# A change to a kernel

A Trainium2 kernel in Tile. Each change is traced through the code before it is run; then its result is given, and at the end why.

## The inputs

From the reference program:

~~~python
D_MODEL = 1024
BATCH = 1
SEQ = 512
DEPTH = 1
CHUNK = 64
Q_BLOCK = 128
EPS = 1e-6
D_MIX = D_MODEL
M_HEADS = 4
M_WIDTH = D_MIX // 2
M_HEAD_DIM = M_WIDTH // M_HEADS
CONV_WIDTH = 4
A_HEADS = 4
A_WIDTH = D_MIX - M_WIDTH
A_HEAD_DIM = A_WIDTH // A_HEADS
A_QK_DIM = A_HEAD_DIM // 2
IN_SIZES = (2 * M_WIDTH, M_WIDTH, M_WIDTH, M_HEADS, M_HEADS, A_WIDTH, A_WIDTH, A_WIDTH)
IN_COLS = sum(IN_SIZES)
IN_SPLITS = tuple(int(s) for s in np.cumsum(IN_SIZES)[:-1])
N_GROUPS = 4
EXPERTS_PER_GROUP = 8
N_EXPERTS = N_GROUPS * EXPERTS_PER_GROUP
TOP_K = 2
D_EXPERT = D_MODEL // 2
MOE_BLOCK = 256
PLE_DIM = 256
MIX_WIDTH = D_MODEL
POOL_WIDTH = MIX_WIDTH // 2
POOL_WINDOWS = (2, 4, 8, 16)
N_POOL_GROUPS = len(POOL_WINDOWS)
POOL_GROUP = POOL_WIDTH // N_POOL_GROUPS
HEAD_DIM = 64
ATTN_WIDTH = MIX_WIDTH - POOL_WIDTH
N_Q_HEADS = ATTN_WIDTH // HEAD_DIM
N_KV_HEADS = 2
GQA_GROUP = N_Q_HEADS // N_KV_HEADS
KV_WIDTH = N_KV_HEADS * HEAD_DIM
WINDOW = 128
BLOCK = 128
def setup_inputs(seed=0):
    out = dict(first_inputs(seed))
    for name, value in second_inputs(seed + 1).items():
        if name != "x":
            out[name + "_2"] = value
    return out
def setup_inputs(seed=0):
    import zlib
    import numpy as np
    out = dict(_drawn_inputs(seed))
    spreads = {}
    factors = {'norm1_w': 2.843,
     'b_igate': 64.0,
     'conv_b': 4.494,
     'm_norm_w': 3.349,
     'q_norm_w': 5.755,
     'k_norm_w': 4.75,
     'lambda_q1': 5.272,
     'a_norm_w': 3.881,
     'norm2_w': 3.847,
     'b_group': 6.177,
     'b_expert': 4.472,
     'attn_sinks_2': 200.0,
     'ln1_b_2': 2.889,
     'ln2_b_2': 3.154,
     'b_ple_gate_2': 8.0}
    for name, (base, spread) in spreads.items():
        noise = np.random.default_rng([zlib.crc32(name.encode()), seed]).standard_normal(out[name].shape)
        drawn = base * np.exp(spread * noise) if base else spread * noise
        out[name] = __import__('jax').numpy.asarray(drawn.astype(out[name].dtype))
    for name, factor in factors.items():
        out[name] = (out[name] * factor).astype(out[name].dtype)
    return out
~~~

## The kernel

This version passes the check below. Parts that the changes do not touch are left out, as marked.

~~~python
import math
from contextlib import ExitStack
import concourse.bass as bass
import concourse.tile as tile
from concourse import mybir
from concourse._compat import with_exitstack
F32 = mybir.dt.float32
F32R = mybir.dt.float32r
I32 = mybir.dt.int32
U32 = mybir.dt.uint32
AF = mybir.ActivationFunctionType
ALU = mybir.AluOpType
AX = mybir.AxisListType
PSUM = bass.MemoryType.PSUM
S, D = 512, 1024
NT = 4
EPS = 1e-6
BIG = 1e30
WB = 2112
LAMBDA_INIT = 0.8 - 0.6 * math.exp(0.0)
@with_exitstack
def hybrid_moe_block(ctx: ExitStack, tc: tile.TileContext, A, out):
    nc = tc.nc
    V, P, T, G = nc.vector, nc.scalar, nc.tensor, nc.gpsimd
    def bcast(ap, n, offset=0):
        return bass.AP(tensor=ap.tensor, offset=ap.offset + offset, ap=[[0, 128], [1, n]])
    const = ctx.enter_context(tc.tile_pool(name="const", bufs=1))
    small = ctx.enter_context(tc.tile_pool(name="small", bufs=4))
    big = ctx.enter_context(tc.tile_pool(name="big", bufs=3))
    psp = ctx.enter_context(tc.tile_pool(name="psp", bufs=2, space=PSUM))
    slots = ctx.enter_context(tc.tile_pool(name="slots", bufs=1, side="right"))
    NSLOT = 11
    RO = (10, 0, 1, 2, 4, 3, 5, 6, 7, 8, 9)
    def slot(i, dt=F32):
        return slots.tile([128, WB], dt, name=f"slot{i}", tag=f"s{i}")
    cur = {"raw": (0, 1), "hi": (2, 3), "lo": (4, 5), "n": 0}
    NPS = {"mm": 3, "sc": 2, "pt": 2, "po": 1}
    def bank(tag, shape=(128, 512)):
        return psp.tile(list(shape), F32, name=f"ps_{tag}", tag=tag, bufs=NPS[tag])
    def big_tile(shape, dt, name):
        return big.tile(shape, dt, name=name, tag="b16", bufs=3)
    def wload(parts, nk, n):
        raw = slot(cur["raw"][cur["n"] % 2])
        rv = raw[:, :nk * n].rearrange("p (k n) -> p k n", k=nk)
        o = 0
        for src, c, *ks in parts:
            if ks:
                nc.sync.dma_start(rv[:, ks[0]:ks[1]], src)
            else:
                nc.sync.dma_start(rv[:, :, o:o + c], src)
                o += c
        return rv
    def wsplit(rv, nk, n):
        hi = slot(cur["hi"][cur["n"] % 2], F32R)
        lo = slot(cur["lo"][cur["n"] % 2], F32R)
        cur["n"] += 1
        hv = hi[:, :nk * n].rearrange("p (k n) -> p k n", k=nk)
        lv = lo[:, :nk * n].rearrange("p (k n) -> p k n", k=nk)
        for h in range(2):
            s = slice(nk // 2 * h, nk // 2 * (h + 1))
            P.activation(hv[:, s], rv[:, s], AF.Copy)
            V.tensor_tensor(lv[:, s], rv[:, s], hv.bitcast(F32)[:, s], op=ALU.subtract)
        return hv, lv
    def wblock(parts, nk=8, n=256):
        return wsplit(wload(parts, nk, n), nk, n)
    def mm3(ps, lh, ll, rh, rl, first=True, last=True):
        seq = list(zip(lh, rh)) + list(zip(lh, rl)) + list(zip(ll, rh))
        for i, (a, b) in enumerate(seq):
            T.matmul(ps, a, b, start=first and i == 0, stop=last and i == len(seq) - 1)
    def rsqrt(dst, xh, n):
        t = small.tile([128, n], I32, name=f"rsi{n}")
        V.tensor_scalar(t, xh.bitcast(I32), 1, None, op0=ALU.logical_shift_right)
        y = small.tile([128, n], F32, name=f"rsy{n}")
        V.tensor_scalar(y.bitcast(I32), t, -1.0, 1593268703.0, op0=ALU.mult, op1=ALU.add)
        a = small.tile([128, n], F32, name=f"rsa{n}")
# ... lines 76 to 82 left out
    def run_all(*gens):
        gens = [iter(g) for g in gens]
        while gens:
            gens = [g for g in gens if next(g, StopIteration) is not StopIteration]
    x_in = A["x"].rearrange("o (t p) d -> p (o t) d", p=128)
    w_in = A["w_in"].rearrange("o (k p) n -> p (o k) n", p=128)
    es1 = ExitStack()
    pA = es1.enter_context(tc.tile_pool(name="pA", bufs=1))
    esx = ExitStack()
    px = esx.enter_context(tc.tile_pool(name="px", bufs=2))
    xts = []
    n1row = px.tile([128, D], F32, name="n1row", bufs=1)
    for t in range(NT):
        xt = px.tile([128, D], F32, name="xt", bufs=4)
        nc.sync.dma_start(xt, x_in[:, t])
        xts.append(xt)
        if t == 0:
            nc.scalar.dma_start(n1row, bcast(A["norm1_w"], D))
    def wi(c0, n):
        return [(w_in[:, :, c0:c0 + n], n)]
    C_MV, C_MO, C_G, C_AQ, C_AK, C_AV = 1024, 1536, 2048, 2056, 2568, 3080
    jp = const.tile([128, 128], I32)
    G.iota(jp, pattern=[[1, 128]], base=0, channel_multiplier=-1)
    ident = const.tile([128, 128], F32)
# ... lines 107 to 111 left out
    def half_ms(ss, n, eps):
        ms = small.tile([128, 1], F32, name="ms")
        V.tensor_scalar(ms, ss, 0.5 / n, 0.5 * eps, op0=ALU.mult, op1=ALU.add)
        return ms
    def turn(src, t, dh, dl, nch=8, c0=0):
        for j in range(0, nch, 4):
            pt = bank("pt", (128, 4, 128))
            for c in range(4):
                T.transpose(pt[:, c], src[:, (j + c) * 128:(j + c + 1) * 128], ident)
            ts = slice(t * 128, (t + 1) * 128)
            P.activation(dh[:, c0 + j:c0 + j + 4, ts], pt, AF.Copy)
            V.tensor_tensor(dl[:, c0 + j:c0 + j + 4, ts], pt, dh.bitcast(F32)[:, c0 + j:c0 + j + 4, ts], op=ALU.subtract)
    for t in range(NT):
        xn = px.tile([128, D], F32, name="xn")
        ss = small.tile([128, 1], F32, name="ss")
        P.activation(xn, xts[t], AF.Square, accum_out=ss)
        rs = small.tile([128, 1], F32, name="rs")
# ... lines 129 to 134 left out
    wk = es1.enter_context(tc.tile_pool(name="wk", bufs=2, reuse_waits="tile"))
    tri_incl = pA.tile([128, 128], F32)
    V.tensor_scalar(tri_incl, jp, 0.0, None, op0=ALU.is_ge)
    tri_strict = const.tile([128, 128], F32)
    V.tensor_scalar(tri_strict, jp, 0.0, None, op0=ALU.is_gt)
    ones = const.tile([128, 128], F32)
    V.memset(ones, 1.0)
    maskadd = pA.tile([128, 128], F32)
    V.tensor_scalar(maskadd, jp, 0.0, -BIG, op0=ALU.is_lt, op1=ALU.mult)
    NR = 56
    vrow = pA.tile([NR, 128], F32)
    VC = {}
# ... lines 147 to 157 left out
    cols = const.tile([128, NR], F32)
    def col(nm, i=0):
        c = VC[nm] + i
        return cols[:, c:c + 1]
    lam4 = pA.tile([128, 4, 64], F32)
    for i, nm in enumerate(("lambda_q1", "lambda_k1", "lambda_q2", "lambda_k2")):
        G.dma_start(lam4[:, i], bcast(A[nm], 64))
    gb = pA.tile([128, 8], F32)
    G.dma_start(gb[:, 0:4], bcast(A["b_igate"], 4))
    G.dma_start(gb[:, 4:8], bcast(A["b_fgate"], 4))
    mnw = pA.tile([128, 128], F32)
    G.dma_start(mnw, bcast(A["m_norm_w"], 128))
    anw = pA.tile([128, 128], F32)
# ... lines 171 to 174 left out
    neglam = const.tile([128, 1], F32)
    le = small.tile([128, 2], F32, name="le")
    lj = small.tile([128, 64], F32, name="lj")
# ... lines 178 to 180 left out
    lx = small.tile([128, 2], F32, name="lx")
    P.activation(lx, le, AF.Exp)
    V.scalar_tensor_tensor(neglam, lx[:, 1:2], LAMBDA_INIT, lx[:, 0:1], op0=ALU.subtract, op1=ALU.subtract)
    wqk = const.tile([128, 1], F32)
    V.scalar_tensor_tensor(wqk, col("q_norm_w"), 0.125, col("k_norm_w"), op0=ALU.mult, op1=ALU.mult)
    V.tensor_scalar(anw, anw, 1.0 - LAMBDA_INIT, None, op0=ALU.mult)
    def tok_proj(w, t, ncol, c0=0):
        hi, lo = w
        ps = bank("mm")
        ts = slice(t * 128, (t + 1) * 128)
        mm3(ps[:, :ncol], [hTh[:, k, ts] for k in range(8)], [hTl[:, k, ts] for k in range(8)],
            [hi[:, k, c0:c0 + ncol] for k in range(8)], [lo[:, k, c0:c0 + ncol] for k in range(8)])
        return ps
    def feat_proj(w, c0):
        hi, lo = w
        ps = bank("mm")
        mm3(ps, [hi[:, k, c0:c0 + 128] for k in range(8)], [lo[:, k, c0:c0 + 128] for k in range(8)],
            [hTh[:, k] for k in range(8)], [hTl[:, k] for k in range(8)])
        return ps
    mv1 = slot(10)[:, :NT * 4 * 129].rearrange("p (t h d) -> p t h d", t=NT, h=4)
    gpre = pA.tile([128, NT, 8], F32)
    V.memset(mv1[:, :, :, 128:129], 1.0)
# ... lines 203 to 205 left out
    def qk_slab(hd, i):
        if hd not in qks:
            qks[hd] = slot(6 + hd)
        return qks[hd][:, i * S:(i + 1) * S]
    def hm_slab(chunk, i):
        pr = (chunk // 2 + 2) % 4
        if pr not in hms:
            hms[pr] = slot(6 + pr, F32R)
        j = 2 * (chunk % 2) + i
        return hms[pr][:, j * S:(j + 1) * S]
    def qk_units(c0, b, is_k, blk=None):
        blk = blk or wblock(wi(c0 + 256 * b, 256))
        qn = []
        for t in range(NT):
            ps = tok_proj(blk, t, 256)
            sq = wk.tile([128, 256], F32, name="sq")
            P.activation(sq, ps[:, :256], AF.Square)
            q = wk.tile([128, 4, 64], F32, name="qn", bufs=5)
            P.activation(q, ps[:, :256].rearrange("p (g d) -> p g d", g=4), AF.Copy)
            ss = small.tile([128, 4], F32, name="qss")
            V.tensor_reduce(ss, sq.rearrange("p (g d) -> p g d", g=4), axis=AX.X, op=ALU.add)
            ms = small.tile([128, 4], F32, name="qms")
            V.tensor_scalar(ms, ss, 0.5 / 64, 0.5 * EPS, op0=ALU.mult, op1=ALU.add)
            rs = small.tile([128, 4], F32, name="qrs")
            rsqrt(rs, ms, 4)
            G.tensor_tensor(q, q, rs[:, :, None].to_broadcast([128, 4, 64]), op=ALU.mult)
            qn.append(q)
            yield
        for h in range(2):
            hd = 2 * b + h
# ... lines 236 to 246 left out
            else:
                aqT[hd] = qk_slab(hd, 0)
                P.activation(aqT[hd], ptf, AF.Copy)
        yield
    def copy_units(c0, b, dst):
        blk = wblock(wi(c0 + 256 * b, 256))
        for t in range(NT):
            ps = tok_proj(blk, t, 256)
            dst(t, b, ps[:, :256])
            yield
    def av_dst(t, b, ps):
        P.activation(av[:, t, 256 * b:256 * b + 256], ps, AF.Copy)
    def mv_dst(t, b, ps):
        P.activation(mv1[:, t, 2 * b:2 * b + 2, :128], ps.rearrange("p (h d) -> p h d", h=2), AF.Copy)
    def mo_units(b):
        n = 256 if b == 0 else 264
        blk = wblock(wi(C_MO + 256 * b, n), n=n)
        for t in range(NT):
            ps = tok_proj(blk, t, n)
            th = wk.tile([128, 256], F32, name="sq")
            P.activation(th, ps[:, :256], AF.Tanh, scale=0.5)
            if b:
                V.tensor_tensor(gpre[:, t], ps[:, 256:264], gb, op=ALU.add)
            V.tensor_scalar(tsg[:, t, 256 * b:256 * b + 256], th, 1.0, None, op0=ALU.add)
            yield
    def diff_units(h):
        po = bank("po", (128, NT, 128))
        r0s = small.tile([128, NT], F32, name="r0s")
        for t in range(NT):
            L = (t + 1) * 128
            ts = slice(t * 128, t * 128 + 128)
            nm = small.tile([128, 2], F32, name="nm")
            sm = small.tile([128, 2], F32, name="sm")
            p = []
            for c in range(2):
# ... lines 282 to 287 left out
                pc = wk.tile([128, S], F32, name=f"p{c}")
                P.activation(pc[:, :L], sc[:, :L], AF.Exp, bias=nm[:, c:c + 1], accum_out=sm[:, c:c + 1])
                p.append(pc)
            yield
            rr = small.tile([128, 2], F32, name="rr")
            V.reciprocal(rr, sm)
            V.tensor_copy(r0s[:, t:t + 1], rr[:, 0:1])
            cc = small.tile([128, 1], F32, name="cc")
# ... lines 296 to 300 left out
            aT = wk.tile([128, 4, 128], F32, name="aT")
# ... lines 302 to 304 left out
        o = wk.tile([128, NT, 128], F32, name="oh")
        V.tensor_tensor(o, po, r0s[:, :, None].to_broadcast([128, NT, 128]), op=ALU.mult)
        yield
        norm_turn(o, anw, EPS, 4 + h)
        yield
    def norm_turn(o, wrow, eps, chunk):
        sq = wk.tile([128, NT, 128], F32, name="nsq", bufs=1)
        P.activation(sq, o, AF.Square)
        ss = small.tile([128, NT], F32, name="qss")
        V.tensor_reduce(ss, sq, axis=AX.X, op=ALU.add)
        ms = small.tile([128, NT], F32, name="qms")
        V.tensor_scalar(ms, ss, 0.5 / 128, 0.5 * eps, op0=ALU.mult, op1=ALU.add)
        rs = small.tile([128, NT], F32, name="qrs")
# ... lines 318 to 327 left out
    gcol = pA.tile([128, NT, 4], F32)
    em = pA.tile([128, NT, 4], F32)
    mrow_d = tc.dram_tile([4, S], F32, name="mrow_d")
    def gates():
        gi = gpre[:, :, 0:4]
        gf = gpre[:, :, 4:8]
        gt = pA.tile([128, 6, NT, 4], F32, name="gt")
        P.activation(gt[:, 0], gf, AF.Abs)
        P.activation(gt[:, 1], gt[:, 0], AF.Exp, scale=-1.0)
        P.activation(gt[:, 2], gt[:, 1], AF.Ln, bias=1.0)
        V.tensor_scalar(gt[:, 3], gf, 0.0, None, op0=ALU.min)
        V.tensor_tensor(gt[:, 3], gt[:, 3], gt[:, 2], op=ALU.subtract)
        pF = bank("sc", (128, NT, 4))
# ... lines 341 to 348 left out
        grow = wk.tile([4, S], F32, name="p0")
        V.tensor_copy(grow, pg)
        Mrow = wk.tile([4, S], F32, name="p1")
# ... lines 352 to 359 left out
    def mlstm_proj_units(h):
        blk = wblock([(w_in[:, :, h * 128:(h + 1) * 128], 128), (w_in[:, :, 512 + h * 128:512 + (h + 1) * 128], 128)])
        for i in range(2):
            ps = feat_proj(blk, 128 * i)
            ch = 4 * i + h
            y = wk.tile([128, S], F32, name=f"mqk{i}", bufs=2)
# ... lines 366 to 370 left out
            th = wk.tile([128, S], F32, name="cth", bufs=1)
            P.activation(th, y, AF.Tanh, scale=0.5)
            V.scalar_tensor_tensor(y, th, 1.0, y, op0=ALU.add, op1=ALU.mult)
            mqk[h, i] = y
            yield
    def mlstm_units(h):
        q, k = mqk[h, 0], mqk[h, 1]
        MB = wk.tile([128, S], F32, name="MB", bufs=2)
        nc.sync.dma_start(MB, bass.AP(tensor=mrow_d.tensor, offset=mrow_d.offset + h * S, ap=[[0, 128], [1, S]]))
        V.tensor_scalar(MB, MB, -1.0, None, op0=ALU.mult)
        dm = wk.tile([128, 4, 128], F32, name="dm", bufs=1)
        V.tensor_tensor(dm, MB.rearrange("p (a b) -> p a b", a=4),
                        maskadd[:, None, :].to_broadcast([128, 4, 128]), op=ALU.add)
        PT = []
        for j in range(NT):
            n = S - 128 * j
            d = wk.tile([128, n], F32, name=f"D{j}", bufs=1)
# ... lines 388 to 392 left out
            V.scalar_tensor_tensor(d, ps[:, :n], 0.25 * 128.0 ** -0.5, d, op0=ALU.mult, op1=ALU.mult)
            PT.append(d)
            yield
        o = wk.tile([128, NT, 128], F32, name="oh")
        for t in range(NT):
# ... lines 398 to 400 left out
            da = small.tile([128, 1], F32, name="da")
            V.tensor_scalar(da, pn[:, 128:129], -1.0, em[:, t, h:h + 1], op0=ALU.mult, op1=ALU.max)
            V.tensor_scalar(da, pn[:, 128:129], da, None, op0=ALU.max)
            rd = small.tile([128, 1], F32, name="rd")
# ... lines 405 to 407 left out
            if t % 2:
                yield
        norm_turn(o, mnw, 4 * EPS, h)
        yield
    run_all(qk_units(C_AQ, 0, False, blk0))
    run_all(qk_units(C_AK, 0, True))
    run_all(copy_units(C_AV, 0, av_dst))
    run_all(diff_units(0), qk_units(C_AQ, 1, False))
    run_all(diff_units(1), qk_units(C_AK, 1, True))
    run_all(copy_units(C_AV, 1, av_dst))
    run_all(diff_units(2), mo_units(1))
    gates()
    run_all(diff_units(3), mo_units(0))
    run_all(copy_units(C_MV, 0, mv_dst))
    run_all(copy_units(C_MV, 1, mv_dst))
    run_all(mlstm_proj_units(0))
    run_all(mlstm_units(0), mlstm_proj_units(1))
    run_all(mlstm_units(1), mlstm_proj_units(2))
    w_out = A["w_out"].rearrange("o (k p) n -> p (o k) n", p=128)
    x1 = big_tile([128, NT, D], F32, "x1")
    def wo_tile(w, ws, ks, t, c0, n):
        ps = bank("mm")
        ts = slice(t * 128, (t + 1) * 128)
        mm3(ps[:, :n], [hmTh[k][:, ts] for k in ks], [hmTl[k][:, ts] for k in ks],
            [w[0][:, i, ws:ws + n] for i in range(len(ks))], [w[1][:, i, ws:ws + n] for i in range(len(ks))])
        xs = x1[:, t, c0:c0 + n]
        V.tensor_tensor(xs, ps[:, :n], xs, op=ALU.add)
    def woA_units():
        for b in range(4):
            w = wblock([(w_out[:, 4:8, 256 * b:256 * b + 256], 256, 0, 4), (w_out[:, 0:2, 256 * b:256 * b + 256], 256, 4, 6)],
                       nk=6, n=256)
            for t in range(NT):
                wo_tile(w, 0, (4, 5, 6, 7, 0, 1), t, 256 * b, 256)
                yield
    run_all(mlstm_units(2), mlstm_proj_units(3))
    nc.sync.dma_start(x1, x_in)
    run_all(mlstm_units(3), woA_units())
    woB = wblock([(w_out[:, 2:4], D)], nk=2, n=D)
    es1.close()
    wg_d = A["w_gate"].rearrange("o e (k p) n -> (o e) p k n", p=128)
    wu_d = A["w_up"].rearrange("o e (k p) n -> (o e) p k n", p=128)
    wd_d = A["w_down"].rearrange("o e (k p) n -> (o e) p k n", p=128)
    chunk_src = []
    for pr in range(16):
        for src in (wg_d, wu_d):
            for kh in range(2):
                for e in (2 * pr, 2 * pr + 1):
                    chunk_src.append(src[e, :, 4 * kh:4 * kh + 4, :])
        for nh in range(2):
            for e in (2 * pr, 2 * pr + 1):
                chunk_src.append(wd_d[e, :, :, 512 * nh:512 * nh + 512])
    chunks = []
    ring = []
    P_PLE = 9
    cap = [12 * P_PLE + NSLOT - 3]
    def next_slot(what, dt=F32):
        ring.append(what)
        return slot(RO[(len(ring) - 1) % NSLOT], dt)
    def load_chunks(at):
        while len(chunks) < min(cap[0], len(chunk_src)) and (len(ring) < NSLOT or ring[-NSLOT] < at):
            c = next_slot(len(chunks))[:, :2048].rearrange("p (k n) -> p k n", k=4)
            nc.sync.dma_start(c, chunk_src[len(chunks)])
            chunks.append(c)
    es_rt = ExitStack()
    prt = es_rt.enter_context(tc.tile_pool(name="prt", bufs=1, reuse_waits="tile"))
    es2 = ExitStack()
    pR = es2.enter_context(tc.tile_pool(name="pR", bufs=2, reuse_waits="tile"))
    wr = prt.tile([128, 8, 36], F32, name="wr")
    G.dma_start(wr[:, :, 0:4], A["w_group"].rearrange("o (k p) n -> p (o k) n", p=128))
    G.dma_start(wr[:, :, 4:36], A["w_expert"].rearrange("o (k p) n -> p (o k) n", p=128))
    rb = prt.tile([128, 36], F32, name="rb")
    G.dma_start(rb[:, 0:4], bcast(A["b_group"], 4))
    G.dma_start(rb[:, 4:36], bcast(A["b_expert"], 32))
    pin = prt.tile([128, NT, 256], F32, name="pin")
    G.dma_start(pin, A["p_2"].rearrange("a b (t p) c -> p (a b t) c", p=128))
    praw = prt.tile([128, 2, D], F32, name="praw")
    G.dma_start(praw, A["w_ple_2"].rearrange("o (k p) n -> p (o k) n", p=128))
    for k in range(8):
        V.tensor_scalar(wr[:, k], wr[:, k], col("norm2_w", k), None, op0=ALU.mult)
    ioti = pR.tile([128, 256], I32, name="ioti", bufs=1)
    G.iota(ioti, pattern=[[1, 256]], base=0, channel_multiplier=0)
    io256 = prt.tile([128, 256], F32, name="io256")
    G.tensor_copy(io256, ioti)
    iogi = pR.tile([128, 4, 8], I32, name="iogi", bufs=1)
    G.iota(iogi, pattern=[[1, 4], [0, 8]], base=0, channel_multiplier=0)
    iog = prt.tile([128, 32], F32, name="iog")
    G.tensor_copy(iog, iogi.rearrange("p a b -> p (a b)"))
    lg = prt.tile([128, NT, 40], F32, name="lg")
    G.memset(lg, -3.0e38)
    g8 = prt.tile([128, NT, 8], F32, name="g8")
    e8 = prt.tile([128, NT, 8], F32, name="e8")
    ef = prt.tile([128, NT, 2], F32, name="ef")
    oh = prt.tile([128, NT, 2, 32], F32, name="oh_e")
    tot = prt.tile([128, NT, 32], F32, name="tot")
    rk = prt.tile([128, NT, 2], F32, name="rk")
    slotn = prt.tile([128, NT, 2], F32, name="slotn")
    wt = prt.tile([128, NT, 2], F32, name="wt")
    h2h = big_tile([128, NT, D], F32R, "h2h")
    h2l = big_tile([128, NT, D], F32R, "h2l")
    def one_hot(oh_, sl, t, n):
        o = prt.tile([128, 256], F32, name="o1", bufs=2)
        V.tensor_scalar(o[:, :n], io256[:, :n], sl[:, t, 0:1], None, op0=ALU.is_equal)
        V.scalar_tensor_tensor(oh_[:, t, :n], io256[:, :n], sl[:, t, 1:2], o[:, :n], op0=ALU.is_equal, op1=ALU.add)
    def group_hot():
        return prt.tile([128, NT, 256], F32R, name="ohp", bufs=1)
    def route_tile(t):
        xr = x1[:, t]
        s2 = small.tile([128, 2], F32, name="s2")
        for j in range(2):
            sq = pR.tile([128, 512], F32, name="sq2")
            P.activation(sq, xr[:, 512 * j:512 * j + 512], AF.Square, accum_out=s2[:, j:j + 1])
        hT = pR.tile([128, 8, 128], F32, name="h2T")
# ... lines 520 to 524 left out
        ss = small.tile([128, 1], F32, name="ss")
        V.tensor_tensor(ss, s2[:, 0:1], s2[:, 1:2], op=ALU.add)
        rs = small.tile([128, 1], F32, name="rs")
# ... lines 528 to 534 left out
        gix = small.tile([128, 8], U32, name="gix")
        V.max_index(gix, g8[:, t], lg[:, t, 0:8])
        gf_ = small.tile([128, 1], F32, name="gixf")
        V.tensor_copy(gf_, gix[:, 0:1])
        el = small.tile([128, 32], F32, name="el")
# ... lines 540 to 542 left out
        eix = small.tile([128, 8], U32, name="eix")
# ... lines 544 to 551 left out
        oj = small.tile([128, 2, 32], F32, name="oj")
        V.tensor_tensor(oj, oh[:, t], pc[:, None, :].to_broadcast([128, 2, 32]), op=ALU.mult)
        V.tensor_reduce(rk[:, t], oj, axis=AX.X, op=ALU.add)
        far = small.tile([128, 2], F32, name="far")
        V.tensor_scalar(far, rk[:, t], 64.0, -65536.0, op0=ALU.is_ge, op1=ALU.mult)
        near = small.tile([128, 2], F32, name="near")
# ... lines 558 to 561 left out
        if t < NT - 1:
            h2 = pR.tile([128, D], F32, name="h2", bufs=1)
# ... lines 564 to 569 left out
    hot0 = group_hot()
    load_chunks(0)
    for t in range(NT):
        wo_tile(woB, 0, (2, 3), t, 0, 512)
        wo_tile(woB, 512, (2, 3), t, 512, 512)
        route_tile(t)
    es2.close()
    es3 = ExitStack()
    mp = es3.enter_context(tc.tile_pool(name="mp", bufs=2, reuse_waits="tile"))
    def evict_x(xT, j, ps, nb, n):
        if (j // nb) % 2:
            w = cols[:, VC["norm2_w"] + j:VC["norm2_w"] + j + nb, None]
            V.tensor_tensor(xT[:, j:j + nb, :n], ps, w.to_broadcast([128, nb, n]), op=ALU.mult)
        else:
            for c in range(nb):
                P.activation(xT[:, j + c, :n], ps[:, c], AF.Copy, scale=col("norm2_w", j + c))
    def dispatch(oh_, n, by_tile=False):
        xT = mp.tile([128, 8, 256], F32, name="xT", bufs=1)
        nb = 512 // n
        def part(ps, j, c, t):
            ds_ = slice((j + c) * 128, (j + c) * 128 + 128)
            for i, hh in enumerate((h2h, h2l)):
                T.matmul(ps[:, c], hh[:, t, ds_], oh_[:, t, :n],
                         start=i == 0 and t == 0 and (c == 0 or not by_tile), stop=i == 1 and t == NT - 1,
                         skip_group_check=by_tile)
        if by_tile:
            pss = [bank(b, (128, nb, n)) for b in ("mm", "mm", "mm", "po")]
            for t in range(NT):
                for j in range(4):
                    for c in range(nb):
                        part(pss[j], nb * j, c, t)
            for j in range(4):
                evict_x(xT, nb * j, pss[j], nb, n)
            return xT
        for j in range(0, 8, nb):
            ps = bank("pt", (128, nb, n))
            for c in range(nb):
                for t in range(NT):
                    part(ps, j, c, t)
            evict_x(xT, j, ps, nb, n)
        return xT
    def turn_hot(oh_, c0, n):
        pt = bank("pt", (128, NT, 128))
        for t in range(NT):
            T.transpose(pt[:n, t], oh_.bitcast(F32)[:, t, c0:c0 + n], ident)
        oT = mp.tile([128, NT, 128], F32R, name="oT", bufs=2)
        P.activation(oT[:n], pt[:n], AF.Copy)
        return oT
    def expert_rows(xT, c0, n, hot, wsrc):
        ne = n // 64
        gu = []
        for m in range(2):
            ps = bank("mm")
            for kh in range(2):
                for k in range(4):
                    for e in range(ne):
                        T.matmul(ps[64 * e:64 * e + 64], xT[:, 4 * kh + k, c0 + 64 * e:c0 + 64 * e + 64],
                                 wsrc(m, kh, e, k),
                                 start=kh == 0 and k == 0, stop=kh == 1 and k == 3, skip_group_check=True)
            gu.append(ps)
        oT, ws = hot()
        sl = mp.tile([128, 512], F32, name="sl", bufs=1)
        P.activation(sl[:n], gu[0][:n], AF.Silu)
        V.tensor_tensor(sl[:n], sl[:n], gu[1][:n], op=ALU.mult)
        pt = bank("pt", (128, 4, 128))
        for c in range(4):
            T.transpose(pt[:, c, :n], sl[:n, c * 128:(c + 1) * 128], ident[:n, :n])
        hT = mp.tile([128, 4, 128], F32, name="hT", bufs=1)
        P.activation(hT[:, :, :n], pt[:, :, :n], AF.Copy)
        for nh in range(2):
            ps = bank("mm")
            for k in range(4):
                for e in range(ne):
                    T.matmul(ps[64 * e:64 * e + 64], hT[:, k, 64 * e:64 * e + 64], wsrc(2, nh, e, k),
                             start=k == 0, stop=k == 3, skip_group_check=True)
            yh = mp.tile([128, 512], F32R, name="yh", bufs=2)
            yl = mp.tile([128, 512], F32R, name="yl", bufs=2)
            P.activation(yh[:n], ps[:n], AF.Copy, scale=ws[:n])
            V.scalar_tensor_tensor(yl[:n], ps[:n], ws[:n], yh.bitcast(F32)[:n], op0=ALU.mult, op1=ALU.subtract)
            for t in range(NT):
                pc = bank("sc")
                T.matmul(pc, oT[:n, t], yh[:n], start=True, stop=False)
                T.matmul(pc, oT[:n, t], yl[:n], start=False, stop=True)
                xs = x1[:, t, 512 * nh:512 * nh + 512]
                V.tensor_tensor(xs, pc, xs, op=ALU.add)
    xT = dispatch(hot0, 256, by_tile=True)
    gw = prt.tile([128, NT, 8], F32, name="gw")
    for t in range(NT):
        V.tensor_scalar(gw[:, t, 0:1], g8[:, t, 0:1], -1.0, None, op0=ALU.mult)
        P.activation(gw[:, t, 4:8], lg[:, t, 0:4], AF.Exp, bias=gw[:, t, 0:1], accum_out=gw[:, t, 1:2])
    V.tensor_tensor(gw[:, :, 2:3], e8[:, :, 1:2], e8[:, :, 0:1], op=ALU.subtract)
    P.activation(gw[:, :, 2:3], gw[:, :, 2:3], AF.Exp)
    V.scalar_tensor_tensor(gw[:, :, 3:4], gw[:, :, 2:3], 1.0, gw[:, :, 1:2], op0=ALU.add, op1=ALU.mult)
    V.reciprocal(wt[:, :, 0:1], gw[:, :, 3:4])
    V.tensor_tensor(wt[:, :, 1:2], wt[:, :, 0:1], gw[:, :, 2:3], op=ALU.mult)
    wd = prt.tile([128, NT, 2, 32], F32, name="wd")
    V.tensor_tensor(wd, oh, wt[:, :, :, None].to_broadcast([128, NT, 2, 32]), op=ALU.mult)
    V.tensor_tensor(wd[:, :, 0], wd[:, :, 0], wd[:, :, 1], op=ALU.add)
    wds = prt.tile([128, NT, 32, 2], F32R, name="wds")
    V.tensor_copy(wds[:, :, :, 0], wd[:, :, 0])
    V.tensor_tensor(wds[:, :, :, 1], wd[:, :, 0], wds.bitcast(F32)[:, :, :, 0], op=ALU.subtract)
    def slot_weights(oh_, c0, pr):
        pw = bank("po", (128, 4))
        for t in range(NT):
            T.matmul(pw, oh_[:, t, c0:c0 + 128], wds[:, t, 2 * pr:2 * pr + 2].rearrange("p e i -> p (e i)"),
                     start=t == 0, stop=t == NT - 1)
        ws = mp.tile([128, 1], F32, name="ws", bufs=3)
        for e in range(2):
            V.tensor_reduce(ws[64 * e:64 * e + 64], pw[64 * e:64 * e + 64, 2 * e:2 * e + 2], axis=AX.X, op=ALU.add)
        return ws
    def overflow():
        pcn = bank("po", (128, 32))
        for t in range(NT):
            T.matmul(pcn, ones, tot[:, t], start=t == 0, stop=t == NT - 1)
        novi = prt.tile([128, 32], I32, name="novi")
        V.tensor_scalar(novi, pcn, 1.0, -1.0, op0=ALU.max, op1=ALU.add)
        V.tensor_scalar(novi, novi, 6, None, op0=ALU.logical_shift_right)
        nov = prt.tile([128, 32], F32, name="nov")
        V.tensor_copy(nov, novi)
        oincl = prt.tile([128, 32], F32, name="oincl")
        V.tensor_tensor_scan(oincl, nov, nov, 0.0, op0=ALU.add, op1=ALU.bypass)
        obase = prt.tile([128, 32], F32, name="obase")
        V.tensor_tensor(obase, oincl, nov, op=ALU.subtract)
        novt = prt.tile([1, 1], I32, name="novt")
        V.tensor_copy(novt, oincl[0:1, 31:32])
        n_over = nc.values_load(novt[0:1, 0:1], min_val=0, max_val=15)
        with tc.If(n_over > 0):
            rki = prt.tile([128, NT, 2], I32, name="rki")
            V.tensor_copy(rki, rk)
            rqi = prt.tile([128, 2, NT, 2], I32, name="rqi")
            V.tensor_scalar(rqi[:, 0], rki, 6, None, op0=ALU.logical_shift_right)
            V.tensor_scalar(rqi[:, 1], rki, 63, None, op0=ALU.bitwise_and)
            rq = prt.tile([128, 2, NT, 2], F32, name="rq")
            V.tensor_copy(rq, rqi)
            osl = prt.tile([128, NT, 2], F32, name="osl")
            for t in range(NT):
                oj = small.tile([128, 2, 32], F32, name="oj")
                V.tensor_tensor(oj, oh[:, t], obase[:, None, :].to_broadcast([128, 2, 32]), op=ALU.mult)
                b0 = small.tile([128, 2], F32, name="ob0")
                V.tensor_reduce(b0, oj, axis=AX.X, op=ALU.add)
                q0 = small.tile([128, 2], F32, name="q0")
                V.tensor_scalar(q0, rq[:, 0, t], 0.0, 65536.0, op0=ALU.is_equal, op1=ALU.mult)
                V.tensor_tensor(b0, b0, rq[:, 0, t], op=ALU.add)
                V.tensor_scalar(b0, b0, -1.0, 64.0, op0=ALU.add, op1=ALU.mult)
                V.tensor_tensor(b0, b0, rq[:, 1, t], op=ALU.add)
                V.tensor_tensor(osl[:, t], b0, q0, op=ALU.subtract)
            ce = prt.tile([1, 16, 32], F32, name="oce")
            V.tensor_tensor(ce, io256[0:1, :16, None].to_broadcast([1, 16, 32]),
                            oincl[0:1, None, :].to_broadcast([1, 16, 32]), op=ALU.is_ge)
            oe = prt.tile([1, 16], F32, name="oe")
            V.tensor_reduce(oe, ce, axis=AX.X, op=ALU.add)
            oei = prt.tile([1, 16], I32, name="oei")
            V.tensor_scalar(oei, oe, 31.0, None, op0=ALU.min)
            oetab = tc.dram_tile([16, 1], I32, name="oetab")
            with nc.allow_non_contiguous_dma(reason="a small table"):
                nc.sync.dma_start(oetab.rearrange("b o -> o b"), oei)
            with tc.For_i(0, n_over, 1) as i:
                ei = prt.tile([1, 1], I32, name="lei")
                nc.sync.dma_start(ei, oetab[bass.ds(i, 1)])
                ev = nc.sync.value_load(ei[0:1, 0:1], min_val=0, max_val=31)
                oh_ = group_hot()
                pw = bank("po", (128, 2))
                for t in range(NT):
                    one_hot(oh_, osl, t, 64)
                    for c in range(2):
                        o = prt.tile([128, 256], F32, name="o1", bufs=2)
                        V.tensor_scalar(o[:, :64], io256[:, :64], osl[:, t, c:c + 1], None, op0=ALU.is_equal)
                        T.matmul(pw[:64, 0:1], o[:, :64], wt[:, t, c:c + 1], start=t == 0 and c == 0,
                                 stop=t == NT - 1 and c == 1)
                ws = mp.tile([128, 1], F32, name="ws", bufs=3)
                V.tensor_copy(ws[:64], pw[:64, 0:1])
                xT = dispatch(oh_, 64)
                oT = turn_hot(oh_, 0, 64)
                def wsrc(m, half, e, k):
                    w = mp.tile([128, 512], F32, name="lw", bufs=2)
                    src = (wg_d, wu_d, wd_d)[m][bass.ds(ev, 1)].rearrange("e p k n -> p (e k) n")
                    nc.sync.dma_start(w, src[:, 4 * half + k] if m < 2 else src[:, k, 512 * half:512 * half + 512])
                    return w
                expert_rows(xT, 0, 64, lambda: (oT, ws), wsrc)
                V.tensor_scalar(osl, osl, -64.0, None, op0=ALU.add)
    ple = tc.dram_tile([S, D], F32, name="ple")
    def ple_rows():
        cap[0] = len(chunk_src)
        wv = [next_slot(-1, F32R)[:, :2 * D].rearrange("p (k n) -> p k n", k=2) for _ in range(2)]
        P.activation(wv[0], praw, AF.Copy)
        V.tensor_tensor(wv[1], praw, wv[0].bitcast(F32), op=ALU.subtract)
        pT = next_slot(-1, F32R)[:, :4 * S].rearrange("p (i k s) -> p i k s", i=2, k=2)
        for k in range(2):
            pt = bank("pt", (128, 4, 128))
            for t in range(NT):
                T.transpose(pt[:, t], pin[:, t, k * 128:(k + 1) * 128], ident)
            ptf = pt.rearrange("p a b -> p (a b)")
            P.activation(pT[:, 0, k], ptf, AF.Copy)
            V.tensor_tensor(pT[:, 1, k], ptf, pT.bitcast(F32)[:, 0, k], op=ALU.subtract)
        for t in range(NT):
            ts = slice(t * 128, (t + 1) * 128)
            for h in range(2):
                ps = bank("mm")
                hs = slice(512 * h, 512 * h + 512)
                mm3(ps, [pT[:, 0, k, ts] for k in range(2)], [pT[:, 1, k, ts] for k in range(2)],
                    [wv[0][:, k, hs] for k in range(2)], [wv[1][:, k, hs] for k in range(2)])
                pst = mp.tile([128, 512], F32, name="pst", bufs=1)
                P.activation(pst, ps, AF.Copy, scale=0.5)
                nc.scalar.dma_start(ple[ts, hs], pst)
    for g in range(8):
        if g:
            oh_ = group_hot()
            sl = small.tile([128, NT, 2], F32, name="slp")
            V.tensor_scalar(sl, slotn, -256.0 * g, None, op0=ALU.add)
            for t in range(NT):
                one_hot(oh_, sl, t, 256)
            xT = dispatch(oh_, 256)
        else:
            oh_ = hot0
        for i in range(2):
            pr = 2 * g + i
            if pr == P_PLE:
                ple_rows()
            def wsrc(m, half, e, k):
                c = 12 * pr + 4 * m + 2 * half
                if e == 0 and k == 0:
                    load_chunks(c)
                return chunks[c + e][:, k]
            def hot():
                return turn_hot(oh_, 128 * i, 128), slot_weights(oh_, 128 * i, pr)
            expert_rows(xT, 128 * i, 128, hot, wsrc)
        if g == 0:
            overflow()
    es3.close()
    es_rt.close()
    FR = [RO[(len(ring) + i) % NSLOT] for i in range(NSLOT)]
    cur.update(raw=(FR[0], FR[1]), hi=(FR[2], FR[3]), lo=(FR[4], FR[5]), n=0)
    w_in2 = A["w_in_2"].rearrange("o (k p) n -> p (o k) n", p=128)
    def wi2(*spans):
        return wblock([(w_in2[:, :, a:b], b - a) for a, b in spans])
    kv = wi2((1024, 1280))
    h_h = big_tile([128, 8, S], F32R, "h_h")
    h_l = big_tile([128, 8, S], F32R, "h_l")
    def tok3(w, t, ncol, c0=0):
        hi, lo = w
        ps = bank("mm")
        ts = slice(t * 128, (t + 1) * 128)
        mm3(ps[:, :ncol], [h_h[:, k, ts] for k in range(8)], [h_l[:, k, ts] for k in range(8)],
            [hi[:, k, c0:c0 + ncol] for k in range(8)], [lo[:, k, c0:c0 + ncol] for k in range(8)])
        return ps
    def feat3(w, c0, ps=None, a=0, b=S):
        hi, lo = w
        ps = ps or bank("mm")
        mm3(ps[:, a:b], [hi[:, k, c0:c0 + 128] for k in range(8)], [lo[:, k, c0:c0 + 128] for k in range(8)],
            [h_h[:, k, a:b] for k in range(8)], [h_l[:, k, a:b] for k in range(8)])
        return ps
    def quad(i):
        return slot(i, F32R)[:, :4 * S].rearrange("p (c s) -> p c s", c=4)
    yTh = quad(FR[7]), quad(FR[8])
    yTl = quad(FR[9]), quad(FR[10])
    es6 = ExitStack()
    pa = es6.enter_context(tc.tile_pool(name="pa", bufs=2, reuse_waits="tile"))
    scr = pa.tile([128, NT, 2, 256], F32, name="sc")
    ndi = scr.bitcast(I32)[:, 0, 0]
    G.iota(ndi, pattern=[[1, 256]], base=-128, channel_multiplier=-1)
    nd, ob, ob2 = scr[:, 1, 0], scr[:, 2, 0], scr[:, 3, 0]
    V.tensor_copy(nd, ndi)
    V.tensor_scalar(ob, nd, 0.0, -BIG, op0=ALU.is_gt, op1=ALU.mult)
    V.tensor_scalar(ob2, nd, -128.0, -BIG, op0=ALU.is_le, op1=ALU.mult)
    V.tensor_tensor(ob, ob, ob2, op=ALU.add)
    bias = slot(FR[6])[:, :2048].rearrange("p (c g j) -> p c g j", c=4, g=2)
    for c in range(4):
        for g in range(2):
            V.scalar_tensor_tensor(bias[:, c, g], nd, 2.0 ** -(4 * g + c + 1), ob, op0=ALU.mult, op1=ALU.add)
    sink = pa.tile([128, 2, 4], F32, name="sink", bufs=1)
    nc.scalar.dma_start(sink.rearrange("p a b -> p (a b)"), bcast(A["attn_sinks_2"], 8))
    wp = pa.tile([128, 4, 128], F32, name="wp", bufs=1)
    nc.scalar.dma_start(wp, A["w_pool_2"].rearrange("o g c d -> c (o g) d"))
    cnt = pa.tile([128, 16], I32, name="cnt", bufs=1)
    G.iota(cnt, pattern=[[1, 16]], base=1, channel_multiplier=0)
    cfix = pa.tile([128, 5, 16], F32, name="cfix", bufs=1)
# ... lines 846 to 849 left out
    kT = [pa.tile([128, S], F32, name=f"kT{g}", bufs=1) for g in range(2)]
    vv = pa.tile([128, NT, 128], F32, name="vv", bufs=1)
    ya = pa.tile([128, NT, 512], F32, name="ya", bufs=1)
    pads = [pa.tile([128, 16 + S], F32, name=f"pad{i}", bufs=1) for i in range(3)]
# ... lines 854 to 857 left out
    def swa_units(c, qT):
        sc = pa.tile([128, NT, 2, 256], F32, name="sc")
        mx = small.tile([128, NT, 2], F32, name="wmx")
        for n in range(NT):
# ... lines 862 to 869 left out
            if n % 2:
                yield
        sk = sink[:, None, :, c].to_broadcast([128, NT, 2])
        V.tensor_tensor(mx, mx, sk, op=ALU.max)
        nm = small.tile([128, NT, 2], F32, name="wnm")
        V.tensor_scalar(nm, mx, -1.0, None, op0=ALU.mult)
        es_ = small.tile([128, NT, 2], F32, name="wes")
        V.tensor_tensor(es_, nm, sk, op=ALU.add)
        P.activation(es_, es_, AF.Exp)
        sm = small.tile([128, NT, 2], F32, name="wsm")
        po = bank("po", (128, NT, 2, 64))
        for n in range(NT):
# ... lines 882 to 884 left out
            eT = pa.tile([128, 2, 2, 128], F32, name="eT")
# ... lines 886 to 898 left out
            if n % 2:
                yield
        V.tensor_tensor(sm, sm, es_, op=ALU.add)
        rr = small.tile([128, NT, 2], F32, name="wrr")
        V.reciprocal(rr, sm)
        for n in range(NT):
            V.tensor_tensor(ya[:, n].rearrange("p (g c d) -> p g c d", g=2, c=4)[:, :, c], po[:, n],
                            rr[:, n, :, None].to_broadcast([128, 2, 64]), op=ALU.mult)
        yield
    def pool_group(g, ps):
        w = 2 ** (g + 1)
# ... lines 910 to 917 left out
        dT = pa.tile([128, S], F32, name="dT", bufs=1)
# ... lines 919 to 925 left out
    def q_units(b):
        q0 = 512 + 128 * b
        w = wi2(*[(q0 + 256 * g + 64 * c, q0 + 256 * g + 64 * c + 64) for c in range(2) for g in range(2)])
        for c in range(2):
            ps = feat3(w, 128 * c)
            qT = pa.tile([128, S], F32, name="qT")
            P.activation(qT, ps, AF.Copy)
            qTs[2 * b + c] = qT
            yield
    def u_units(b):
        w = wi2((256 * b, 256 * b + 256))
        for c in range(2):
            ps = feat3(w, 128 * c)
            pool_group(2 * b + c, ps)
            yield
    for t in range(NT):
        turn(x1[:, t], t, h_h, h_l)
# ... lines 943 to 949 left out
    ALPHA = 2.0 ** 0.25
    def wo2_block(r0, nh):
        return wblock([(w_out2[:, r0:r0 + 4, 512 * nh:512 * nh + 512], 512)], nk=4, n=512)
    def wo2_tile(w, ks, t, nh):
        ps = bank("mm")
        ts = slice(t * 128, (t + 1) * 128)
        mm3(ps, [yTh[k // 4][:, k % 4, ts] for k in ks], [yTl[k // 4][:, k % 4, ts] for k in ks],
            [w[0][:, i] for i in range(4)], [w[1][:, i] for i in range(4)])
        xs = x1[:, t, 512 * nh:512 * nh + 512]
        if ks[0] == 0:
            V.scalar_tensor_tensor(xs, xs, ALPHA, ps, op0=ALU.mult, op1=ALU.add)
        else:
            V.tensor_tensor(xs, ps, xs, op=ALU.add)
    def wo2A_units():
        for nh in range(2):
            w = wo2_block(0, nh)
            for t in range(NT):
                wo2_tile(w, (0, 1, 2, 3), t, nh)
                yield
    run_all(swa_units(0, qTs[0]), u_units(1))
    run_all(swa_units(1, qTs[1]), q_units(1))
# ... lines 971 to 976 left out
    pv = es7.enter_context(tc.tile_pool(name="pv", bufs=2, reuse_waits="tile"))
    def row(nm):
        t = pv.tile([128, D], F32, name="row")
        nc.scalar.dma_start(t, bcast(A[nm], D))
        return t
    bst = [const.tile([128, 2, 6], F32, name=f"bst{t}") for t in range(NT)]
    def ln_stats(t, h):
        V.bn_stats(bst[t][:, h], x1[:, t, 512 * h:512 * h + 512])
    def layer_norm(t, gr, br):
        mv = small.tile([128, 2], F32, name="bmv")
        V.bn_aggr(mv, bst[t])
        ve = small.tile([128, 1], F32, name="ms")
        V.tensor_scalar(ve, mv[:, 1:2], 0.5, 0.5e-5, op0=ALU.mult, op1=ALU.add)
        rs = small.tile([128, 1], F32, name="rs")
        rsqrt(rs, ve, 1)
        V.scalar_tensor_tensor(x1[:, t], x1[:, t], mv[:, 0:1], gr, op0=ALU.subtract, op1=ALU.mult)
        V.scalar_tensor_tensor(x1[:, t], x1[:, t], rs, br, op0=ALU.mult, op1=ALU.add)
# ... lines 994 to 1005 left out
    pf = es7.enter_context(tc.tile_pool(name="pf", bufs=2, reuse_waits="tile"))
    pv = pf
    for hf in range(2):
        qs = [pf.tile([128, 4, S], F32R, name=f"fq{i}", bufs=1) for i in range(3)] + [quad(FR[6 + i]) for i in range(5)]
        fh = [qs[2 * (i // 4)][:, i % 4] for i in range(16)]
        fl = [qs[2 * (i // 4) + 1][:, i % 4] for i in range(16)]
        def ff1_out(i, ps):
            r = pf.tile([128, S], F32, name="fr")
            P.activation(r, ps, AF.Relu)
            V.tensor_tensor(r, ps, r, op=ALU.mult)
            P.activation(fh[i], r, AF.Copy)
            V.tensor_tensor(fl[i], r, fh[i].bitcast(F32), op=ALU.subtract)
        for b in range(8):
            c0 = 2048 * hf + 256 * b
            w = wblock([(w_ff1[:, :, c0:c0 + 256], 256)])
            if hf == 0 and b == 0:
                ps2 = [bank("mm"), bank("mm")]
                for a in (0, 256):
# ... lines 1024 to 1032 left out
        for nb in range(4):
            cs = slice(256 * nb, 256 * nb + 256)
            last = hf == 1 and nb == 3
            pss = [bank("mm"), bank("mm"), bank("sc"), bank("sc")]
            ws = {}
            def ff2(t, kg):
                hi, lo = ws[kg]
                ts = slice(t * 128, (t + 1) * 128)
                mm3(pss[t][:, :256], [fh[8 * kg + k][:, ts] for k in range(8)], [fl[8 * kg + k][:, ts] for k in range(8)],
                    [hi[:, k, :256] for k in range(8)], [lo[:, k, :256] for k in range(8)],
                    first=kg == 0, last=kg == 1)
            def done(t):
                xs = x1[:, t, cs]
                if hf == 0:
                    V.scalar_tensor_tensor(xs, xs, ALPHA, pss[t][:, :256], op0=ALU.mult, op1=ALU.add)
                else:
                    V.tensor_tensor(xs, xs, pss[t][:, :256], op=ALU.add)
                    if nb % 2:
                        ln_stats(t, nb // 2)
# ... lines 1052 to 1066 left out
    pv = es8.enter_context(tc.tile_pool(name="pz", bufs=2, reuse_waits="tile"))
    bg = row("b_ple_gate_2")
    pl = [pv.tile([128, D], F32, name=f"pl{t}", bufs=1) for t in range(NT)]
# ... lines 1070 to 1073 left out
    for b in range(4):
        cs = slice(256 * b, 256 * b + 256)
        w = wblock([(w_pg[:, :, cs], 256)])
        for t in range(NT):
            ps = tok3(w, t, 256)
            z = pv.tile([128, 256], F32, name="z", bufs=4)
# ... lines 1080 to 1085 left out
_INS = ["x", "norm1_w", "w_in", "b_igate", "b_fgate", "conv_w", "conv_b", "m_norm_w", "q_norm_w", "k_norm_w",
# ... lines 1087 to 1090 left out
def kernel(**inputs):
# ... lines 1092 to 1096 left out
    for name in _INS:
        a = _np.ascontiguousarray(inputs[name])
        arrays[f"in_{name}_dram"] = a
        aps[name] = nc.dram_tensor(f"in_{name}_dram", a.shape, mybir.dt.from_np(a.dtype), kind="ExternalInput").ap()
    out = nc.dram_tensor("out_0_dram", (1, S, D), F32, kind="ExternalOutput").ap()
    with tile.TileContext(nc) as tc:
        hybrid_moe_block(tc, aps, out)
    r = _run(nc, [arrays], core_ids=[0])
    return r.results[0]["out_0_dram"]
~~~

## The check

Each version is built for the chip and then run in the instruction-level simulator with its race detector on. The run must end, and the outputs must be finite and agree with the reference within bounds. A version can fail by a data race, a semaphore race, a deadlock, NaN or inf, wrong values, a read of memory that it has not written, or a refusal by the build. The simulator fills memory that was never written with NaN and refuses most reads of bytes that still belong to an earlier tile. Tile gives a tile its slot at its first write; tiles of one tag take their slots in the order in which the code first writes them, while other ready work may be reordered; a deadlock over slots is found when the kernel is built. The race detector takes semaphore waits and drains, with what follows from them, as order. Queue order serves between TensorE's matmuls and transposes, except in the row-tile case below; on another engine it does not order a compute instruction's write after an earlier compute instruction's read, whatever the distance. It also counts as data races, when nothing orders them, two engines on one PSUM bank and 32-partition quadrant, reads included; two matmuls from different row tiles of one tiling mode into one bank and quadrant; and two Pool instructions in which different Q7 cores both read or both write the same 16 partitions, the cores being counted from each operand's start partition. A wait on an engine's compute instruction covers its earlier compute instructions. Most reads of SBUF or PSUM bytes last written under another tensor's name are refused, padding included.

## Change 1, to the kernel above

~~~diff
--- before.py
+++ after.py
@@ -457,15 +457,18 @@
             for e in (2 * pr, 2 * pr + 1):
                 chunk_src.append(wd_d[e, :, :, 512 * nh:512 * nh + 512])
     chunks = []
-    ring = []
-    P_PLE = 9
+    P_PLE = 11
     cap = [12 * P_PLE + NSLOT - 3]
-    def next_slot(what, dt=F32):
-        ring.append(what)
-        return slot(RO[(len(ring) - 1) % NSLOT], dt)
+    free = list(RO)
+    held = []
+    ring_used = [0]
     def load_chunks(at):
-        while len(chunks) < min(cap[0], len(chunk_src)) and (len(ring) < NSLOT or ring[-NSLOT] < at):
-            c = next_slot(len(chunks))[:, :2048].rearrange("p (k n) -> p k n", k=4)
+        while ring_used[0] < at:
+            free.append(held.pop(0))
+            ring_used[0] += 1
+        while free and len(chunks) < min(cap[0], len(chunk_src)):
+            held.append(free.pop(0))
+            c = slot(held[-1])[:, :2048].rearrange("p (k n) -> p k n", k=4)
             nc.sync.dma_start(c, chunk_src[len(chunks)])
             chunks.append(c)
     es_rt = ExitStack()
@@ -615,6 +618,7 @@
         oT = mp.tile([128, NT, 128], F32R, name="oT", bufs=2)
         P.activation(oT[:n], pt[:n], AF.Copy)
         return oT
+    fill = [iter(())]
     def expert_rows(xT, c0, n, hot, wsrc):
         ne = n // 64
         gu = []
@@ -627,6 +631,7 @@
                                  wsrc(m, kh, e, k),
                                  start=kh == 0 and k == 0, stop=kh == 1 and k == 3, skip_group_check=True)
             gu.append(ps)
+            next(fill[0], None)
         oT, ws = hot()
         sl = mp.tile([128, 512], F32, name="sl", bufs=1)
         P.activation(sl[:n], gu[0][:n], AF.Silu)
@@ -652,6 +657,7 @@
                 T.matmul(pc, oT[:n, t], yl[:n], start=False, stop=True)
                 xs = x1[:, t, 512 * nh:512 * nh + 512]
                 V.tensor_tensor(xs, pc, xs, op=ALU.add)
+            next(fill[0], None)
     xT = dispatch(hot0, 256, by_tile=True)
     gw = prt.tile([128, NT, 8], F32, name="gw")
     for t in range(NT):
@@ -750,10 +756,11 @@
     ple = tc.dram_tile([S, D], F32, name="ple")
     def ple_rows():
         cap[0] = len(chunk_src)
-        wv = [next_slot(-1, F32R)[:, :2 * D].rearrange("p (k n) -> p k n", k=2) for _ in range(2)]
+        lent = [free.pop(0) for _ in range(3)]
+        wv = [slot(i, F32R)[:, :2 * D].rearrange("p (k n) -> p k n", k=2) for i in lent[:2]]
         P.activation(wv[0], praw, AF.Copy)
         V.tensor_tensor(wv[1], praw, wv[0].bitcast(F32), op=ALU.subtract)
-        pT = next_slot(-1, F32R)[:, :4 * S].rearrange("p (i k s) -> p i k s", i=2, k=2)
+        pT = slot(lent[2], F32R)[:, :4 * S].rearrange("p (i k s) -> p i k s", i=2, k=2)
         for k in range(2):
             pt = bank("pt", (128, 4, 128))
             for t in range(NT):
@@ -761,6 +768,7 @@
             ptf = pt.rearrange("p a b -> p (a b)")
             P.activation(pT[:, 0, k], ptf, AF.Copy)
             V.tensor_tensor(pT[:, 1, k], ptf, pT.bitcast(F32)[:, 0, k], op=ALU.subtract)
+        yield
         for t in range(NT):
             ts = slice(t * 128, (t + 1) * 128)
             for h in range(2):
@@ -771,6 +779,9 @@
                 pst = mp.tile([128, 512], F32, name="pst", bufs=1)
                 P.activation(pst, ps, AF.Copy, scale=0.5)
                 nc.scalar.dma_start(ple[ts, hs], pst)
+                if t == NT - 1 and h == 1:
+                    free.extend(lent)
+                yield
     for g in range(8):
         if g:
             oh_ = group_hot()
@@ -784,7 +795,9 @@
         for i in range(2):
             pr = 2 * g + i
             if pr == P_PLE:
-                ple_rows()
+                load_chunks(12 * pr)
+                fill[0] = ple_rows()
+                next(fill[0])
             def wsrc(m, half, e, k):
                 c = 12 * pr + 4 * m + 2 * half
                 if e == 0 and k == 0:
@@ -797,7 +810,7 @@
             overflow()
     es3.close()
     es_rt.close()
-    FR = [RO[(len(ring) + i) % NSLOT] for i in range(NSLOT)]
+    FR = free + held
     cur.update(raw=(FR[0], FR[1]), hi=(FR[2], FR[3]), lo=(FR[4], FR[5]), n=0)
     w_in2 = A["w_in_2"].rearrange("o (k p) n -> p (o k) n", p=128)
     def wi2(*spans):
~~~

### Trace

1. The diff, hunk by hunk.
- Loader: `ring` and `next_slot` go. `free` starts as `RO`, `held` is a FIFO of slot indices, and `ring_used[0]` counts released chunks. `P_PLE` goes from 9 to 11, so `cap` = 12*11+8 = 140.
- `fill = [iter(())]` is added, with `next(fill[0], None)` after each gate/up bank and at the end of each down half.
- `ple_rows` becomes a generator. It takes three slots as `lent`, yields once after the transposes and once per (t, h), and extends `free` before the last yield.
- The call site runs `load_chunks(12 * pr)`, builds the generator and advances it once.
- `FR = free + held` replaces the ring rotation.
- Touched: tags s0..s10, PSUM tags mm, pt, `pst`, and DRAM `ple`.

2. Loader at the start. `load_chunks(0)` releases nothing and loads chunks 0..10 into RO order 10,0,1,2,4,3,5,6,7,8,9, leaving `free` empty. The old code did the same, since `len(ring) < NSLOT` held eleven times.
At `load_chunks(2)`, chunks 0 and 1 are popped from `held`, so slots 10 and 0 are freed, then chunks 11 and 12 take them. The old condition `ring[-NSLOT] < at` let chunk 11 replace chunk 0 while 0 < 2. The order is equal.

3. Is a slot re-requested before its last reader is written in the code? `wsrc` calls `load_chunks(c)` with c = 12pr+4m+2half at e=0, k=0, so chunks below c are released. For m=0, half=1, c = 12pr+2 and chunks 12pr and 12pr+1 were read by the kh=0 matmuls, all emitted. For m=2, half=0, c = 12pr+8 and the gate/up chunks are consumed. At m=2, half=1, c = 12pr+10. The next pair opens with 12pr+12. No chunk is released before its last matmul is emitted.

4. Are the chunks needed always loaded? At call c, chunks c and c+1 must exist. With 11 slots, at most 11 chunks from c onward are loaded, up to the cap. Before pair 11 the cap is 140, so chunks 0..139 may exist. At pr=10 the last call is c=130: held 130..139 is 10 chunks, and one slot remains free. The count closes at the next step.

5. Call site at pr=11: `load_chunks(132)` releases 130 and 131. Held is 132..139, eight chunks, and `free` has three slots. The cap is still 140, because `cap[0] = len(chunk_src)` runs only inside the generator body, so nothing is loaded.
`next(fill[0])` sets the cap to 192 and pops three from `free`, which is then empty. The three pops succeed. The released slots' last readers are the pr=10 matmuls, already emitted.

6. With three slots lent, does pair 11 stay supplied? At call 132, `free` is empty. At 134, slots of 132 and 133 free and load 140, 141. At 136: 142, 143. At 138: 144, 145. At 140: 146, 147, with 140 and 141 loaded. At 142: 148, 149. Eight slots carry c..c+7, so the need for c, c+1 is always met.

7. Generator pacing. `expert_rows` has four `next` calls: m=0, m=1, nh=0, nh=1. The yields are one after the transposes (consumed at the call site) plus eight. pr=11: t=0 and t=1. pr=12: t=2 and t=3, all eight consumed.
The eighth `next` comes after nh=1 of pr=12 and runs `free.extend(lent)` before yielding. By then its mm3, activation and DMA are emitted. Reuse of the lent slots starts at pr=13, `load_chunks(156)`, after every reader. A further `next` in pr=13 ends the generator and returns None.

8. Is pr=12 supplied? Held after call 142 is 142..149. At 144: 144..151. At 154 it is 154..161. At 156, releasing 154, 155 leaves held 156..161 and `free` = lent 3 + 2 = 5 slots, loading 162..166. `lent` precedes the released slots in `free`; only order changes. At the end, held after c=190 is 190, 191.

9. pr=11 is g=5, i=1; pr=12 is g=6, i=0. Between them come `one_hot` and `dispatch`, using pt. Does `overflow` meet the generator? It runs at g == 0, when `fill[0]` is the empty iterator, so its `expert_rows` inside the If and the loop calls `next(iter(()), None)` and emits nothing. Its `wsrc` is its own and does not touch `load_chunks`.

10. PSUM tag mm has three buffers. In `expert_rows`, `gu[0]` takes one, then the filler takes an mm bank and finishes with the activation to `pst`, then `gu[1]` takes one, then a second filler takes another.
Sequence: A=gu0, B=fill, C=gu1, then the fourth needs a slot. Slots are given at first write in order. Is the fourth (second filler) able to obtain one? A and C are live until `P.activation(sl[:n], gu[0][:n], AF.Silu)` and the multiply, which come later in code. B is released by `P.activation(pst, ps, ...)`, already emitted. So the second filler can take B's slot: live are then A, C and one filler, three in all.

11. Could that wait cycle? If it takes B's slot, filler 2's first matmul on PE waits for filler 1's evacuation on ScalarE. That activation needs filler 1's matmuls and `pst` free, bufs=1, with its previous DMA to `ple` from the scalar queue. For its data the DMA needs only the previous activation. None of these depends on anything after filler 2. Then nh=0 takes a bank: filler 2's or A after Silu. Tile may reorder, but the first writes keep code order, and the work that frees B's bank comes before filler 2 in the code, so no cycle forms here.

12. Does a filler share a bank with an open accumulation group? Fillers come after `stop` for each group, and `mm3` starts and stops in its own bank. After nh=1 all `pc` sums are closed. Two live tiles hold distinct mm banks.

13. Tile lifetimes. `praw`, `pin` live in prt with bufs=1 until `es_rt.close()`; the generator's last read of them is before its first yield. `pst` is from mp, closed by `es3.close()` after g=7, with fillers done at pr=12. `pst` writes `ple[ts, hs]` for all eight (t, h), complete coverage. `ple`'s later reader sits in left-out lines after the loop; Tile tracks the DRAM tile's writes.

14. Late binding. The generator body refers to `ts`, `hs`, `k`, `t` as its own locals. `lent` is local as well. `free`, `held` are lists mutated in place, with no rebinding of them, and `cap[0]` is an element. Is any of these names rebound before use? `col`, `row`, `bias` come later and are unrelated. `h` in the generator is its own loop variable. In `load_chunks`, `while free and ...` reads the enclosing list. `next` as a builtin is not shadowed; `next_slot` has no remaining caller in the printed lines.

15. Read-before-release with lent slots: tags s*, requested under dtype F32R for the lent tiles and later F32. `slot` allocates [128, WB] in both, 8448 bytes. `wv` views 2048 columns and `pT` 4*512 = 2048. Does each matmul read only written columns? wv[0], wv[1] fully written from praw [128,2,1024]; `pT[:, 0, k]` and `pT[:, 1, k]` written for both k. Yes.
A lent slot's earlier tile is still listed in `chunks`, but those are chunks below 132, never read again.

16. `FR = free + held`: is its length 11, with each index once? Pops move indices between `free`, `held` and `lent`, and `lent` is returned. At the end held = 190, 191 and free = 9, total 11. FR[0..8] are free and FR[9], FR[10] hold chunks 190, 191.
The last `load_chunks` at 190 released up to 189, and the matmuls of 190, 191 are emitted before FR's use. `kv` uses FR[0], FR[2], FR[4]; `yTl` uses FR[9] and FR[10], written later after the PE reads by tracked release. `bias` is FR[6], and `quad(FR[6 + i])` covers 6..10. All are distinct, so no tile waits on a later one.

17. DMA queue order: weight loads on sync wait for slot releases. A load emitted at call c for a slot freed by an earlier matmul waits only for emitted work. After the lent return, load 162 waits for the filler's matmuls, earlier in code. The filler's `ple` writes go out on the scalar queue, waiting on `pst`.

18. ScalarE adds the filler copy between gu[0] and Silu; operands are PSUM to SBUF fp32, legal. The matmul operands remain F32R pairs as before.

19. Weighing. No fault is found. The riskiest new access is the reuse of the lent slots by later weight loads, closed by `free.extend(lent)` placed after the last `mm3` at t=3, h=1; next is the third mm bank for the filler beside both `gu` banks, closed by its own evacuation before its yield. The values computed are unchanged. The forecast is that the version passes, with leftover risk in slot order unseen in the omitted lines.

Verdict before the run: it passes the check (chance of passing: 88 in 100).

### Result

The version passed the check.

## Why change 1 passed

A near version deadlocked:

~~~text
DeadlockException: Deadlock detected!
Tile ohp_7082 (needed by I-7087, InstTensorScalarPtr from kernel.py::510) is waiting for a slot of tag 'ohp' (without tag= or offset=, a tile's tag is its name) of pool 'prt' (bufs=1); all of that tag's slots are held by ohp_6660.
Tile o1_7091 (needed by I-7092, InstTensorScalarPtr from kernel.py::509) is waiting for a slot of tag 'o1' (without tag= or offset=, a tile's tag is its name) of pool 'prt' (bufs=2); all of that tag's slots are held by o1_7085, o1_7088.
Tile slot7_6573 (needed by I-6574, InstDMACopy from kernel.py::469) is waiting for a slot of tag 's7' of pool 'slots' (bufs=1); all of that tag's slots are held by slot7_6485.
[cut]
~~~

From that version to this one (the hunks that bear on the fault; one other is left out):

~~~diff
--- before.py
+++ after.py
@@ -458,13 +458,16 @@
                 chunk_src.append(wd_d[e, :, :, 512 * nh:512 * nh + 512])
     chunks = []
-    ring = []
     P_PLE = 11
     cap = [12 * P_PLE + NSLOT - 3]
-    def next_slot(what, dt=F32):
-        ring.append(what)
-        return slot(RO[(len(ring) - 1) % NSLOT], dt)
+    free = list(RO)
+    held = []
+    ring_used = [0]
     def load_chunks(at):
-        while len(chunks) < min(cap[0], len(chunk_src)) and (len(ring) < NSLOT or ring[-NSLOT] < at):
-            c = next_slot(len(chunks))[:, :2048].rearrange("p (k n) -> p k n", k=4)
+        while ring_used[0] < at:
+            free.append(held.pop(0))
+            ring_used[0] += 1
+        while free and len(chunks) < min(cap[0], len(chunk_src)):
+            held.append(free.pop(0))
+            c = slot(held[-1])[:, :2048].rearrange("p (k n) -> p k n", k=4)
             nc.sync.dma_start(c, chunk_src[len(chunks)])
             chunks.append(c)
@@ -754,8 +757,9 @@
     def ple_rows():
         cap[0] = len(chunk_src)
-        wv = [next_slot(-1, F32R)[:, :2 * D].rearrange("p (k n) -> p k n", k=2) for _ in range(2)]
+        lent = [free.pop(0) for _ in range(3)]
+        wv = [slot(i, F32R)[:, :2 * D].rearrange("p (k n) -> p k n", k=2) for i in lent[:2]]
         P.activation(wv[0], praw, AF.Copy)
         V.tensor_tensor(wv[1], praw, wv[0].bitcast(F32), op=ALU.subtract)
-        pT = next_slot(-1, F32R)[:, :4 * S].rearrange("p (i k s) -> p i k s", i=2, k=2)
+        pT = slot(lent[2], F32R)[:, :4 * S].rearrange("p (i k s) -> p i k s", i=2, k=2)
         for k in range(2):
             pt = bank("pt", (128, 4, 128))
@@ -776,4 +780,6 @@
                 P.activation(pst, ps, AF.Copy, scale=0.5)
                 nc.scalar.dma_start(ple[ts, hs], pst)
+                if t == NT - 1 and h == 1:
+                    free.extend(lent)
                 yield
     for g in range(8):
@@ -790,5 +796,7 @@
             pr = 2 * g + i
             if pr == P_PLE:
+                load_chunks(12 * pr)
                 fill[0] = ple_rows()
+                next(fill[0])
             def wsrc(m, half, e, k):
                 c = 12 * pr + 4 * m + 2 * half
~~~

The easy break is handing the three lent slots to weight loads before the fillers that read them are written. Here `load_chunks` takes only what is in `free`, and `free.extend(lent)` runs after the eighth filler `mm3`, in pair 12. So chunks 162 to 164 get those slots at `load_chunks(156)`, behind every reader.

The near version tagged lent entries -1, and `ring[-NSLOT] < at` is always true for -1. Its generator started after pair 11's first gate bank, so the entries were ring 140 to 142. At `load_chunks(140)` chunks 146 and 147 load, then 148 to 150 go straight into the lent slots. Seven filler products were still to come, the last in pair 13, while pair 12's m=1 matmuls read chunk 148. mm banks are first written in code order, so later fillers wait behind those matmuls, they wait for chunk 148, and it waits for the fillers.

The message fits: ring 140 and chunk 148's ring 151 both give 8 modulo 11, and `RO[8]` is 7. slot7_6485 is likely `wv[0]` and slot7_6573 chunk 148; the ohp and o1 waits are likely downstream. The deciding rule, slots given at first write in code order, comes from the stated check.

On a chip. No chip run of this version is shown, and a pass in the simulator leaves that open.

The trace in hindsight. Steps 6 and 7 decided it, with step 8: eight slots feed pairs 11 and 12, and the loan returns after the last filler `mm3`. Recounted, 140, 149, 156 and 162 to 166 hold.

Step 14 is false in "`col`, `row`, `bias` come later": `def col(nm, i=0):` stands before the loader.

Step 16 is false in "All are distinct": `quad(FR[6 + i])` takes FR[6] to FR[10] again, after `bias`, `yTh` and `yTl` used them. Neither changes the outcome.

The pass settles the third mm bank of steps 10 and 11 for this build. Step 13 rested on left-out lines for the reader of `ple`.

To carry over. When work that borrows rotating slots is split into pieces interleaved with the loader's other consumers, check that each borrowed slot becomes available again only after its last reader has been written. A marker that always counts as released breaks this.
